# A change to a kernel

A Trainium2 kernel in raw Bass. Each change is traced through the code before it is run; then its result is given, and at the end why.

## The inputs

From the reference program:

~~~python
D_MODEL = 1024
BATCH = 1
SEQ = 256
DEPTH = 1
ATT_Q_HEADS = 8
ATT_KV_HEADS = 2
ATT_HEAD_DIM = 64
WINDOW = 128
ATT_BLOCK = 128
GLA_HEADS = 4
GLA_DK = 64
GLA_DV = 128
GLA_GATE_RANK = 16
GLA_GATE_NORMALIZER = 16.0
GLA_CHUNK = 64
N_EXPERTS = 32
TOP_K = 4
D_EXPERT = 1024
SWIGLU_LIMIT = 7.0
SWIGLU_ALPHA = 1.702
MOE_BLOCK = 128
NORM_EPS = 1e-6
ATT_WIDTH = ATT_Q_HEADS * ATT_HEAD_DIM
ATT_KV_WIDTH = ATT_KV_HEADS * ATT_HEAD_DIM
GLA_K_WIDTH = GLA_HEADS * GLA_DK
GLA_V_WIDTH = GLA_HEADS * GLA_DV
MIX_WIDTH = ATT_WIDTH + GLA_V_WIDTH
IN_SPLITS = (ATT_WIDTH, ATT_KV_WIDTH, ATT_KV_WIDTH, GLA_K_WIDTH, GLA_K_WIDTH, GLA_V_WIDTH, GLA_V_WIDTH, GLA_GATE_RANK)
IN_WIDTH = 2 * ATT_WIDTH + 2 * ATT_KV_WIDTH + 2 * GLA_K_WIDTH + 2 * GLA_V_WIDTH + GLA_GATE_RANK - ATT_WIDTH
D_FF = 2816
A_HEADS = 8
A_HEAD_DIM = 64
A_WIDTH = A_HEADS * A_HEAD_DIM
MOBA_BLOCK = 256
MOBA_TOPK = 3
Q_CHUNK = 64
G_GROUPS = 8
G_CHUNK = 128
G_WIDTH = 512
G_GROUP_DIM = G_WIDTH // G_GROUPS
def setup_inputs(seed=0):
    out = dict(first_inputs(seed))
    for name, value in second_inputs(seed + 1).items():
        if name != "x":
            out[name + "_2"] = value
    return out
def setup_inputs(seed=0):
    import zlib
    import numpy as np
    out = dict(_drawn_inputs(seed))
    spreads = {}
    factors = {'g_post_mix': 4.626,
     'g_post_ffn': 8.0,
     'g_gla_norm': 2.715,
     'sinks': 4.359,
     'b_router': 3.606,
     'b_mlp1': 7.807,
     'b_mlp2': 8.0,
     'ffn1_norm_2': 2.792,
     'mix_norm_2': 2.812,
     'gmlp_ln_g_2': 8.0,
     'gmlp_ln_b_2': 45.82,
     'gmlp_b_s_2': 3.798,
     'b_gate_2': 8.0,
     'ffn2_norm_2': 3.149}
    for name, (base, spread) in spreads.items():
        noise = np.random.default_rng([zlib.crc32(name.encode()), seed]).standard_normal(out[name].shape)
        drawn = base * np.exp(spread * noise) if base else spread * noise
        out[name] = __import__('jax').numpy.asarray(drawn.astype(out[name].dtype))
    for name, factor in factors.items():
        out[name] = (out[name] * factor).astype(out[name].dtype)
    return out
~~~

## The kernel

This version passes the check below. Parts that the changes do not touch are left out, as marked.

~~~python
from contextlib import ExitStack
import concourse.bass as bass
from concourse import mybir
ACT = mybir.ActivationFunctionType
ALU = mybir.AluOpType
F32 = mybir.dt.float32
F32R = mybir.dt.float32r
BF16 = mybir.dt.bfloat16
I32 = mybir.dt.int32
AX = mybir.AxisListType.X
D = 1024
NE = 32
EPS = 1e-6
# ... lines 14 to 19 stand in the diff
class Sem:
    def __init__(self, handle):
        self.h = handle
        self.n = 0
class Queue:
    def __init__(self, sem):
        self.sem = sem
        self.items = []
        self.seen = {}
    def wait(self, after):
        for t in after:
            if isinstance(t, list):
                self.wait(t)
            elif t is not None and self.seen.get(t[0], 0) < t[1]:
                self.seen[t[0]] = t[1]
                self.items.append(("wait", t[0].h, t[1]))
    def __call__(self, fn, *after, sig=True, sem=None, by=1):
        self.wait(after)
        s = sem or self.sem
        if sig:
            s.n += by
            self.items.append(("sig", fn, s.h, by))
        else:
            self.items.append(("op", fn))
        return (s, s.n)
    def now(self):
        return (self.sem, self.sem.n)
def play(nc, eng, name, items):
    root = nc.cur_bb
    def run(items):
        for it in items:
            if it[0] == "wait":
                eng.wait_ge(it[1], it[2])
            elif it[0] == "op":
                it[1](eng)
            elif it[0] == "sig":
                it[1](eng).then_inc(it[2], it[3])
            elif it[0] == "step":
                eng.sem_inc(it[1], it[2])
            elif it[0] == "home":
                eng.br(f"{name}_main")
                rare = [i for i in items if i[0] == "either"]
                for _, tag, _, paths, _ in rare:
                    for bound, path in paths:
                        nc.switch_bb(f"{name}_over{bound}_{tag}", parent=root)
                        run(path)
                        eng.br(f"{name}_back{tag}")
                        rare += [i for i in path if i[0] == "either"]
                nc.switch_bb(f"{name}_main", parent=root)
            elif it[0] == "skip":
                _, tag, ap, bound, body, sem, n = it
                count = eng.value_load(ap)
                eng.br_cond(count > bound, f"{name}_more{tag}", f"{name}_less{tag}")
                nc.switch_bb(f"{name}_more{tag}", parent=root)
                run(body)
                eng.br(f"{name}_done{tag}")
                nc.switch_bb(f"{name}_less{tag}", parent=root)
                eng.sem_inc(sem, n)
                eng.br(f"{name}_done{tag}")
                nc.switch_bb(f"{name}_done{tag}", parent=root)
            else:
                _, tag, ap, paths, near = it
                count = eng.value_load(ap)
                for bound, _ in paths:
                    eng.br_cond(count > bound, f"{name}_over{bound}_{tag}", f"{name}_upto{bound}_{tag}")
                    nc.switch_bb(f"{name}_upto{bound}_{tag}", parent=root)
                run(near)
# ... lines 87 to 89 left out
def seldom(queues, far_sems, ap, bound, tag, body, inline=True):
    held = [(q.items, dict(q.seen)) for q in queues]
# ... lines 92 to 95 left out
    for q, (items, seen), s, n in zip(queues, held, far_sems, n0):
# ... lines 97 to 102 left out
def either(queues, sems, far_sems, ap, tag, near, paths):
    held = [(q.items, dict(q.seen)) for q in queues]
    n0, f0 = [s.n for s in sems], [s.n for s in far_sems]
    done = []
    for bound, body in [*paths, (None, near)]:
        for q, (_, seen) in zip(queues, held):
# ... lines 109 to 112 left out
        done.append((bound, [q.items for q in queues], [s.n for s in sems], [s.n for s in far_sems]))
    assert all(d[2] == done[-1][2] for d in done)
    ends = [max(n) for n in zip(*(d[3] for d in done))]
    for i, (q, (items, seen), s) in enumerate(zip(queues, held, far_sems)):
        s.n = ends[i]
        steps = [[("step", s.h, ends[i] - d[3][i])] if ends[i] > d[3][i] else [] for d in done]
        q.items = items
        q.items.append(("either", tag, ap, [(d[0], st + d[1][i]) for d, st in zip(done[:-1], steps)],
                        steps[-1] + done[-1][1][i]))
def two_block_forward(
# ... lines 123 to 125 left out
    rowbc: bass.AP,
    b_ada: bass.AP,
    g_post: bass.AP,
    w_up: bass.AP,
    w_router: bass.AP,
    b1: bass.AP,
    w_ada: bass.AP,
    w_in: bass.AP,
    w_in_tail: bass.AP,
    w_out: bass.AP,
    w_mlp1: bass.AP,
    w_mlp2: bass.AP,
    gu1: bass.AP,
    down1: bass.AP,
    w_in2: bass.AP,
    w_gate2: bass.AP,
    w_br_a: bass.AP,
    w_br_g: bass.AP,
    w_out2: bass.AP,
    gu2: bass.AP,
    down2: bass.AP,
    spatial: bass.AP,
    b_gate2: bass.AP,
    ln2: bass.AP,
    g_final: bass.AP,
    out: bass.AP,
):
    ctx = ExitStack()
    with ctx:
        sem = lambda name: Sem(ctx.enter_context(nc.semaphore(name)))
        bank = [ctx.enter_context(nc.psum_tensor(f"bank{i}", [128, 512], F32)) for i in range(8)]
        pe, act, dve, pool, sp = (Queue(sem(n)) for n in ("pe", "act", "dve", "pool", "sp"))
        rel = sem("rel")
        far_sems = [sem(n) for n in ("far_pe", "far_act", "far_dve")]
        base = (nc.sbuf_base + 31) // 32 * 32
        end = nc.sbuf_usable_end // 32 * 32
        place = {}
        class Arena:
            def __init__(self, lo, hi):
                self.lo, self.at, self.hi = lo, lo, hi
            def __call__(self, name, shape, dt=F32):
                n = 4
                for s in shape[1:]:
                    n *= s
                t = nc.alloc_sbuf_tensor_at(name, shape, dt, offset=self.at)
                place[name] = (self.at, self.at + n)
                self.at += (n + 31) // 32 * 32
                assert self.at <= self.hi, (name, self.at - self.hi)
                return t
        keep = Arena(base, end)
        h = keep("h", [128, 2, D])
        ident = keep("ident", [128, 128])
        ones = keep("ones", [128, 128])
        amask = keep("amask", [128, 4, 128])
        iota = keep("iota", [128, 256])
        zsel = keep("zsel", [128, 64])
        colt = keep("colt", [128, 48])
        rowt = keep("rowt", [128, 168])
        sh1, a1, sh2, a2 = (keep(n, [128, 8]) for n in ("sh1", "a1", "sh2", "a2"))
        stat = keep("stat", [128, 64])
        nhalf = keep("nhalf", [128, 8])
        stat0, stat1 = (keep(n, [128, 32]) for n in ("stat0", "stat1"))
        brs = keep("brs", [128, NE])
        zero = keep("zero", [128, 64])
        near = keep.at
        z0 = near + NEAR * SLOT
        slots = [
# ... lines 193 to 210 stand in the diff
                return [chunk(src(j), s, width) for j, s in enumerate(slots_)]
            ids = []
            for j in range(n):
                if held is not None and turn[0] == chunks[held]["slot"]:
                    turn[0] = (turn[0] + 1) % NEAR
                ids.append(chunk(src(j), turn[0], width))
                turn[0] = (turn[0] + 1) % NEAR
            return ids
        ada = [None] * 3
        ada_src = lambda g: (lambda k: w_ada[k * 128 : (k + 1) * 128, g * 2048 : (g + 1) * 2048])
        ada[0] = stream(ada_src(0), 8)
        c_in_tail = stream(lambda j: w_in_tail[j], 2, 1088)
        c_in, c_out = [], []
        ada[1], ada[2] = [], []
        more = lambda ids, src, n: ids.extend(stream(lambda j, a=len(ids): src(a + j), n))
        more(c_in, lambda j: w_in[j], 4)
        more(ada[1], ada_src(1), 4)
        more(c_in, lambda j: w_in[j], 1)
        more(ada[1], ada_src(1), 4)
        more(c_in, lambda j: w_in[j], 3)
        more(ada[2], ada_src(2), 6)
        ada[2] += stream(lambda j: ada_src(2)(6 + j), 2, slots_=(5, 6))
        c_out = stream(lambda j: w_out[j], 4, slots_=(0, 1, 4, 2))
# ... lines 234 to 247 stand in the diff
        c_bg = stream(lambda j: b_gate2.to_broadcast([128, 2048]), 1)[0]
        c_gate2 = stream(lambda j: w_gate2[j], 8, held=c_bg)
        c_bra = stream(lambda j: w_br_a[j], 2, held=c_bg)
        c_brg = stream(lambda j: w_br_g[j], 2)
        c_out2 = stream(lambda j: w_out2[j], 4)
        c_gu2 = stream(lambda j: gu2[j], 22)
        c_down2 = stream(lambda j: down2[j], 11)
        def mm(o, l, r, start, stop, *after, **kw):
            kw.setdefault("sig", False)
            return pe(lambda e: e.matmul(o, l, r, start=start, stop=stop), *after, **kw)
        def tr(o, i, *after, **kw):
            kw.setdefault("sig", False)
            return pe(lambda e: e.transpose(o, i, ident[:, :]), *after, **kw)
        def af(o, i, func, *after, **kw):
            return act(lambda e: e.activation(o, i, func, **kw), *after)
        def tt(q, o, a, b, op, *after):
            return q(lambda e: e.tensor_tensor(o, a, b, op), *after)
        def ts(q, o, a, s1, op0, *after, s2=None, op1=None):
            if op1 is None:
                return q(lambda e: e.tensor_scalar(o, a, s1, None, op0=op0), *after)
            return q(lambda e: e.tensor_scalar(o, a, s1, s2, op0=op0, op1=op1), *after)
        def stt(o, a, s, b, op0, op1, *after):
            return dve(lambda e: e.scalar_tensor_tensor(o, a, s, b, op0, op1), *after)
        def cp(q, o, i, *after):
            return q(lambda e: e.tensor_copy(o, i), *after)
        def fill(q, o, v, *after):
            return q(lambda e: e.memset(o, v), *after)
        def load(q, s, dst, src, *after):
            return q(lambda e: e.dma_start(dst, src), *after, sem=s, by=16)
        free = [[] for _ in range(8)]
        first = Arena(z0, z0 + 8 * SLOT)
        qtz = first("qtz", [128, 8, 256])
        att_s1 = first("att_s1", [128, 8, 256])
        att_s0 = first("att_s0", [128, 8, 128])
        aq = first("aq", [128, 2, 512])
        s1 = first("s1", [128, 2, 512])
        gv = first("gv", [128, 2, 512])
        gq = first("gq", [128, 2, 256])
        ga = first("ga", [128, 2, 128])
        gat = first("gat", [128, 2, 128])
        gqt, gkt = (first(n, [128, 2, 256]) for n in ("gqt", "gkt"))
        kt1 = first("kt1", [128, 256])
        glog, tmp = (first(n, [128, 2, 256]) for n in ("glog", "tmp"))
        bt, diff = (first(n, [128, 2, 256]) for n in ("bt", "diff"))
        e1, e2, e3 = (first(n, [128, 2, 256]) for n in ("e1", "e2", "e3"))
        klz = first("klz", [128, 3, 256])
        qbz = first("qbz", [128, 2, 2, 256])
        wup = first("wup", [128, 256])
        tri_c = first("tri_c", [128, 128])
        suf_c = first("suf_c", [128, 128])
        rare = Arena(z0 + 8 * SLOT, moe0)
        mod = rare("mod", [128, 512])
        badat = rare("badat", [128, 512])
        gpost = rare("gpost", [128, 512])
        scp = rare("scp", [128, 8, 32])
        wsh = rare("wsh", [128, 8, NE])
        rare = Arena(z0 + 9 * SLOT, moe0)
        gg = rare("gg", [128, D])
        hf = nc.alloc_sbuf_tensor_at("hf", [128, 4, 256], F32, offset=place["gg"][0])
        bias_ada = [nc.alloc_sbuf_tensor_at("badat0", [128, 512], F32, offset=place["gg"][0]), badat]
        wl_last = rare("wl_last", [128, 1024], F32R)
        over = lambda n, first_, last_, shape, dt=F32: Arena(place[first_][0], place[last_][1])(n, shape, dt)
        b1raw = over("b1raw", "qtz", "qtz", [128, 1536])
        b1hi = over("b1hi", "att_s1", "att_s1", [128, 1536], F32R)
        xn = over("xn", "att_s1", "att_s1", [128, 2, D])
        p_t = over("p_t", "qtz", "qtz", [128, 2, 8, 128])
# ... lines 314 to 324 left out
        bias_ada.append(nc.alloc_sbuf_tensor_at("badat2", [128, 512], F32, offset=place["gg2"][0]))
        brow = later("brow", [128, 1536], F32R)
        rare = Arena(z0 + 10 * SLOT, moe0)
# ... lines 328 to 335 left out
        wrt = later("wrt", [128, 8, NE])
        tri_s = later("tri_s", [128, 128])
        s_x, s_cols, s_rows, s_ada, s_post, s_up, s_rt, s_b1 = (
            sem(n) for n in ("s_x", "s_cols", "s_rows", "s_ada", "s_post", "s_up", "s_rt", "s_b1")
        )
        s_gg, s_gg2 = sem("s_gg"), sem("s_gg2")
        for q in (pe, dve):
            q.items.append(("home",))
        t_cols = load(act, s_cols, colt[:, :], cols)
        t_x = load(act, s_x, h[:, :, :], x.rearrange("(b p) d -> p b d", p=128))
        t_zero = fill(pool, zero[:, :], 0.0)
        for g in range(3):
            t_adaz = fill(pool, bias_ada[g][:, :], 0.0)
            t_ada = load(act, s_ada, bias_ada[g][0:128:32, :], b_ada[4 * g : 4 * g + 4, :], t_adaz)
        t_postz = fill(pool, gpost[:, :], 0.0)
        t_post = load(act, s_post, gpost[0:128:32, :], g_post, t_postz)
# ... lines 352 to 393 left out
        def rsqrt_mean(col, n, width, *after):
            r = stat[:, col + n : col + 2 * n]
            t = ts(dve, r, stat[:, col : col + n], 1.0 / width, ALU.mult, *after, s2=EPS, op1=ALU.add)
            return tt(pool, r, r, nhalf[:, 0:n], ALU.pow, t, t_nh)
        def rsqrt_sum(r, first, second, *after):
            t = stt(r, first, EPS, second, ALU.add, ALU.add, *after)
            return tt(pool, r, r, nhalf[:, 0:1], ALU.pow, t, t_nh)
        pieces = []
        def add_pieces(ids, width=1024, gains=None):
            first = len(pieces)
            for i in ids:
                for j in range(2):
                    g = None
                    if gains is not None:
                        k = 2 * ((len(pieces) - first) % 4)
                        g = (gains[:, k : k + 1], gains[:, k + 1 : k + 2])
                    pieces.append({"chunk": i, "half": j, "w": width, "g": g, "ready": None, "used": None})
            return first
        split_at = [0]
        piece_gate = []
        def split_to(k):
            while split_at[0] <= min(k, len(pieces) - 1):
# ... lines 416 to 419 left out
                src = buf(p["chunk"])[:, p["half"] * w : (p["half"] + 1) * w]
                waits = [landed(p["chunk"])] + list(piece_gate)
                if n >= NPIECE:
                    assert pieces[n - NPIECE]["used"]
                    waits.append(pieces[n - NPIECE]["used"])
                if p["g"]:
                    for j, g in enumerate(p["g"]):
                        c = slice(j * w // 2, (j + 1) * w // 2)
                        th = af(hi[:, c], src[:, c], ACT.Copy, *waits, scale=g)
                        tl = stt(lo[:, c], src[:, c], g, hi[:, c].bitcast(F32), ALU.mult, ALU.subtract, th, *waits)
                else:
                    th = af(hi[:, 0:w], src, ACT.Copy, *waits)
                    tl = tt(dve, lo[:, 0:w], src, hi[:, 0:w].bitcast(F32), ALU.subtract, th, *waits)
                p["ready"] = [th, tl]
                if p["half"]:
                    chunks[p["chunk"]]["done"] = tl
# ... lines 436 to 451 left out
        def mod_group(g, b, ks=range(8)):
            for k in ks:
# ... lines 454 to 457 left out
                chunks[i]["done"] = t
# ... lines 459 to 472 left out
        def rows_out(r0, s_, *after):
            t = load(act, s_, mod_rows[r0 : r0 + 2, :], mod[32 * r0 : 32 * r0 + 64 : 32, :], *after)
            mod_read[:] = [t]
            return t
        def rows_in(dst, r0, s_, *after):
            return [load(act, s_, dst[:, 512 * g : 512 * g + 512], mod_rows[r0 + g : r0 + g + 1, :].to_broadcast([128, 512]),
                         *after) for g in range(2)][-1]
        three = lambda ap: ap[:, :].rearrange("p (k t) -> p k t", k=4)
        def evac(q, o, b, t, *after, src=None):
            i = src(bank[b]) if src else bank[b][:, 0 : o.shape[-1]]
            if q is act:
# ... lines 484 to 502 left out
        def first_products(ks):
            for k in ks:
# ... lines 505 to 508 left out
                chunks[i]["done"] = t
# ... lines 510 to 547 left out
        def turns(n, lead, before_last, alone=2):
            seq = [(j, b, NPIECE - 1) for j in range(n) for b in range(2)]
            if isinstance(lead, list):
                seq[: sum(isinstance(i, tuple) for i in lead)] = lead
# ... lines 552 to 558 left out
        def span(first, n, w, b0, xh, xl, ready, hooks=None, lead=None):
            toks = [None, None]
            for turn_ in turns(n, lead, None):
                if not isinstance(turn_, tuple):
                    turn_()
                    continue
                j, b, ahead = turn_
                if hooks and b == 0 and j in hooks:
                    split_to(first + j + NPIECE - 1)
                    hooks[j]()
                hi, lo, got = piece(first + j, ahead)
# ... lines 570 to 578 left out
                if b:
                    pieces[first + j]["used"] = t
# ... lines 581 to 706 left out
        def maxima(tb, banks, s, toks, mask, sink, st, *after):
# ... lines 708 to 718 left out
            if sink is not None:
                t = tt(dve, mx, mx, sink, ALU.max, t, t_rows)
            t_nm = ts(dve, nm, mx, -1.0, ALU.mult, t)
            if sink is not None:
                t_nm = tt(dve, es, sink, nm, ALU.add, t_nm)
            return t_nm
        def exponents(s, t_nm, sink, st):
            _, nm, es, den = (st[:, 8 * i : 8 * i + 8] for i in range(4))
            if sink is not None:
# ... lines 728 to 732 left out
        def normalised(s, t, sink, st):
            mx, _, es, den = (st[:, 8 * i : 8 * i + 8] for i in range(4))
            if sink is not None:
# ... lines 736 to 742 left out
        def columns_1():
# ... lines 744 to 747 left out
            T["wsh"] = tt(pool, wsh[:, :, :], wrt[:, :, :], sh2[:, :].unsqueeze(2).to_broadcast([128, 8, NE]), ALU.mult,
# ... lines 749 to 888 left out
        def columns_2():
# ... lines 890 to 892 left out
            T["wrt"] = tt(dve, wrt[:, :, :], wrt[:, :, :], a2[:, :].unsqueeze(2).to_broadcast([128, 8, NE]), ALU.mult,
                          T["a2"], T["wsh"])
            T["gr"] = tt(dve, mod[:, :], mod[:, :], gpost[:, :], ALU.mult, t, t_post)
        def shift_logits():
# ... lines 897 to 899 left out
            t = mm(bank[7][:, 0:NE], ones[:, :], w, True, True, t, t_ones, *free[7], sig=True)
            T["brs"] = tt(dve, brs[:, :], bank[7][:, 0:NE], brt, ALU.add, t, t_rows)
            free[7] = [T["brs"]]
        def rows(first, nk, xh, xl, ready, b_of, hooks=None, lead=None, before_last=None, alone=2):
            toks = [None, None]
            for turn_ in turns(nk, lead, before_last, alone):
                if turn_ is lead:
                    lead()
                    continue
                if turn_ is before_last:
                    before_last(toks[0])
                    continue
                k, b, ahead = turn_
                if hooks and b == 0 and k in hooks:
                    split_to(first + k)
                    hooks[k]()
                hi, lo, got = piece(first + k, ahead)
# ... lines 917 to 921 left out
                for x_, w_, g in steps:
                    bk = b_of[b][g]
                    t = mm(bank[bk][:, :], st[x_], w_[:, 512 * g : 512 * g + 512],
                           k == 0 and x_ == 0 and w_ is hi, k == nk - 1 and x_ == 1, got, ready(k, b),
                           *(free[bk] if k == 0 else ()), sig=x_ == 1 and (k == nk - 1 or g == 1 and b == 1))
                    toks[b][g] = t
                if b:
                    pieces[first + k]["used"] = t
# ... lines 930 to 950 left out
        rest = []
        t = rows(p_out, 8, mixh, mixl, lambda k, b: T["ov"] if k > 3 else [T["v1"], T["v0"]], y_of,
                 {2: linear_t, 4: shift_logits, 5: columns_2},
                 before_last=lambda t: rest.append(residual(0, t, y_of, gg, T["gg"], 16, tmp2, sqr)),
                 alone=4)
        t_h = [rest[0]()]
        for i, gate_ in enumerate((
            [T["pv"]], [T["pt1"]], [T["ov"], T["o"]], [T["pv"], T["o"]], [pieces[p_out + 3]["used"]], [t_og], [T["o"], T["r"]],
            [T["o"], T["r"]], [], [], [], [],
        )):
            slot_gate[NEAR + i] = gate_
# ... lines 962 to 965 left out
        h2t = nc.alloc_sbuf_tensor_at("h2t", [128, 8, 256], F32, offset=place["xt"][0])
# ... lines 967 to 969 left out
        sq2 = nc.alloc_sbuf_tensor_at("sq2", [128, D], F32, offset=place["oh"][0])
        u_g, u_s, u_l = (moe(n, [128, 512]) for n in ("u_g", "u_s", "u_l"))
        at = moe("at", [128, 4, 128])
        lg, rp, sel, gate, pos = (moe(n, [128, 2, NE]) for n in ("lg", "rp", "sel", "gate", "pos"))
        top8 = moe("top8", [128, 2, 8])
        cnt = moe("cnt", [1, NE], I32)
# ... lines 976 to 981 left out
        at_x = nc.alloc_sbuf_tensor_at("at_x", [128, 4, 64], F32, offset=place["xt_x"][0])
# ... lines 983 to 986 left out
        def columns_of(b):
            toks = []
            for g, bk in enumerate((2, 3)):
# ... lines 990 to 997 left out
        def logits(b, bk):
            for k in range(8):
                t = mm(bank[bk][:, 0:NE], h2t[:, k, b * 128 : b * 128 + 128], wrt[:, k, :], k == 0, k == 7,
                       t_tr[b][k // 4], T["wrt"], *free[bk], sig=k == 7)
            return t
        def chosen(b, bk, t):
            t = t_lg = stt(lg[:, b, :], bank[bk][:, 0:NE], nscale[b], brs[:, :], ALU.mult, ALU.add, t, t_ns[b], T["brs"])
# ... lines 1005 to 1023 left out
        def placed(b, bk, t):
            t_pos[b] = stt(pos[:, b, :], bank[bk][:, 0:NE], 1.0, sel[:, b, :], ALU.add, ALU.mult, t)
# ... lines 1026 to 1040 left out
        rest.append(residual(1, t[1], y_of, gg, T["gg"], 16, tmp2, sqr))
# ... lines 1042 to 1045 left out
        t_h.append(rest[1]())
        for i in (9, 10, 11):
            slot_gate[NEAR + i].append(t_h)
# ... lines 1049 to 1062 left out
        t_p0 = mm(bank[0][:, 0:NE], tri_s[:, :], sel[:, 0, :], True, True, t_sl0, t_tris, *free[0], sig=True)
        mm(bank[1][:, 0:NE], ones[:, :], sel[:, 0, :], True, False, t_ones, *free[1])
        add_nothing(2)
        t_p1 = mm(bank[1][:, 0:NE], tri_s[:, :], sel[:, 1, :], False, True, t_sl1, sig=True)
        placed(0, 0, t_p0)
        placed(1, 1, t_p1)
        mm(bank[0][:, 0:NE], ones[:, :], sel[:, 0, :], True, False, *free[0])
        t_cn = mm(bank[0][:, 0:NE], ones[:, :], sel[:, 1, :], False, True, sig=True)
        add_nothing(1)
        t_first = [[one_hot(dve, oh, 0, s_, b) for b in range(2)] for s_ in range(2)]
        slot_gate[NEAR + 8] += [T["gg2"], T["brs"]]
        t_cnt = cp(dve, cnt[:, :], bank[0][0:1, 0:NE], t_cn)
# ... lines 1075 to 1088 left out
        def weights_t(src, dst, bk, *after):
            for b in range(2):
                t = tr(bank[bk][:, b * 128 : b * 128 + 128], src[:, b, :], *after, *free[bk], sig=b == 1)
            return evac(act, flat(dst[:, :, :]), bk, t), t
        def gather(one_hot, dst, *after, ks=range(8), b0=0, at=slice(0, 128)):
            done = []
            w = at.stop - at.start
            for k in ks:
# ... lines 1097 to 1100 left out
                if k % 4 == 3:
                    for j in range(k - 3, k + 1):
                        src = bank[bk][:, (j % 4) * w : (j % 4) * w + w]
                        if k < 4:
                            t1 = af(dst[:, j, at], src, ACT.Identity, t, scale=a2[:, j : j + 1], bias=sh2[:, j : j + 1])
                        else:
                            t1 = ts(dve, dst[:, j, at], src, a2[:, j : j + 1], ALU.mult, t,
                                    s2=sh2[:, j : j + 1], op1=ALU.add)
                        done.append(t1)
                    free[bk] = [t1]
            return done
# ... lines 1112 to 1132 left out
        def transposed(X, dst, t_a):
            for j in range(4):
                t = tr(bank[X][:, 128 * j : 128 * j + 128], u_l[:, 128 * j : 128 * j + 128], t_a, *free[X], sig=j == 3)
            return evac(act, dst.rearrange("p a b -> p (a b)"), X, t), t
        def first_early(e, qs):
            n = 6 if e < NE - 1 else 8
            return [(k, q) for k in range(n) for q in qs] + [(k, q) for i in (0, 2) for k in range(n, 8) for q in qs[i : i + 2]]
        def bias_1(X, Y, sel_, t_sel_):
            for g, bk in enumerate((X, Y)):
# ... lines 1142 to 1144 left out
        def first(e, steps, X, Y, x_of, t_x_, end):
            t_x = None
            for k, j in steps:
                c = c_w1[e][k]
# ... lines 1149 to 1154 left out
                if j == 3 and end_.get("sem") is rel:
                    chunks[c]["done"] = t
            return t_x, t
        def second(e, ks, Y, t_at, end):
            for k in ks:
                c = c_w2[e][k // 2]
# ... lines 1161 to 1165 left out
                if end_.get("sem") is rel:
                    chunks[c]["done"] = t
# ... lines 1168 to 1176 left out
        def aside(fn, *args):
            held = [q.sem for q in ways]
            for q, s_ in zip(ways, far_sems):
                q.sem = s_
            out_ = fn(*args)
            for q, s_ in zip(ways, held):
                q.sem = s_
# ... lines 1184 to 1188 left out
        def first_near(e, X, sel_, x_of, t_sel_, t_x_):
            pe.wait([t_sel_, T["brow"]])
            bias_near(X, sel_, 512, 0)
            for k in range(8):
                c = c_w1[e][k]
                for j in range(4):
                    end_ = {"sem": rel, "sig": True} if j == 3 else {"sig": k == 7 and j == 1}
                    t = mm(bank[X][32 * j : 32 * j + 32, :], x_of(k)[:, 0:32], buf(c)[:, 512 * j : 512 * j + 512], False, k == 7,
                           landed(c), t_x_[k], **end_)
                chunks[c]["done"] = t
# ... lines 1199 to 1211 left out
        def second_near(e, Y, t_at):
            for k in range(8):
                c = c_w2[e][k // 2]
                for q in range(4):
                    o = (k % 2) * D + 512 * (q % 2) + 256 * (q // 2)
                    end_ = {"sem": rel, "sig": True} if k % 2 and q == 3 else {"sig": False}
                    t = mm(bank[Y][32 * q : 32 * q + 32, 0:256], at[:, k % 4, 32 * (k // 4) : 32 * (k // 4) + 32],
                           buf(c)[:, o : o + 256], False, k == 7, landed(c), t_at, **end_)
                if k % 2:
                    chunks[c]["done"] = t
            return t
        def out_near(Y, y, t):
            free[Y] = []
            for g, q in enumerate((act, dve)):
                for r in range(2):
                    o = y[0:32, 512 * g + 256 * r : 512 * g + 256 * r + 256]
                    i = bank[Y][64 * r + 32 * g : 64 * r + 32 * g + 32, 0:256]
                    if q is act:
# ... lines 1230 to 1233 left out
            return list(free[Y])
        def ask_far(e, n):
            own = lambda i: i[:, 32 * n : 32 * n + 32]
            for b in range(2):
                t_o = ts(dve, oh_x[:, b, :], own(iota), pos[:, b, e : e + 1], ALU.is_equal, far_read(), s2=nscale[b],
                         op1=ALU.mult)
            for b in range(2):
                t_w = ts(dve, ow_x[:, b, :, :], own(iota).unsqueeze(1).to_broadcast([128, 2, 32]), pos[:, b, e : e + 1],
                         ALU.is_equal, s2=gate[:, b, e : e + 1], op1=ALU.mult)
            for s_ in range(2):
                at_ = lambda h_: selt_x[:, s_, 64 * h_ : 64 * h_ + 64].rearrange("p (h j) -> p h j", h=2)
                ts(dve, at_(1 - s_), own(iota).unsqueeze(1).to_broadcast([128, 2, 32]), 0.0, ALU.mult)
# ... lines 1246 to 1273 left out
        def first_far(e, ks, FX, t_x_, end):
            for k in ks:
                c = c_w1[e][k]
# ... lines 1277 to 1292 left out
        def second_far(e, ks, FY, t_at, end):
            for k in ks:
                c = c_w2[e][k // 2]
# ... lines 1296 to 1311 left out
        def meet():
            done = [q.now() for q in ways] + [(s_, s_.n) for s_ in far_sems]
            for q in ways:
                q.wait(done)
# ... lines 1316 to 1326 left out
        def expert(e, beside):
            i, s_ = (e // 2) % 2, e % 2
            X, Y = (0, 1) if s_ == 0 else (2, 3)
            FX, FY = (2, 3) if s_ == 0 else (0, 1)
            before = list(free)
# ... lines 1332 to 1337 left out
            def near():
# ... lines 1339 to 1346 left out
            def middle():
                free[:] = before
                bias_1(X, Y, sel_, t_selt[i])
                t_x, t = first(e, steps, X, Y, x_of, t_xt[i][s_], lambda k: {"sem": rel, "sig": True})
                t_a = swiglu(X, Y, t_x, t)
                if e == NE - 1:
# ... lines 1353 to 1356 left out
                if e == NE - 1:
                    warm(3, FX)
                beside[1]()
                t = second(e, range(8), Y, t_at, lambda k: {"sem": rel, "sig": True} if k % 2 else {})
# ... lines 1361 to 1365 left out
            def far():
                free[:] = before
                aside(lambda: seldom(ways, far_sems, at_e, 96, f"{e}_3", rest_far, inline=False))
                free[FX], free[FY] = before[FX], before[FY]
                t_o, t_w, t_s_ = aside(ask_far, e, 2)
                mine, ends = lambda k: {"sem": far_pe, "sig": k == 7}, lambda k: {"sem": rel, "sig": True}
                at_ = lambda *ks: [(k, j) for k, j in steps if k in ks]
                bias_1(X, Y, sel_, t_selt[i])
                first(e, at_(0, 1, 2), X, Y, x_of, t_xt[i][s_], mine)
                t_x_, t_w = aside(gather_far, FX, FY, t_o, t_w)
                first(e, at_(3), X, Y, x_of, t_xt[i][s_], mine)
                bias_far(FX, t_s_)
                first_far(e, [0], FX, t_x_, ends)
                first(e, at_(4), X, Y, x_of, t_xt[i][s_], mine)
                first_far(e, [1, 2], FX, t_x_, ends)
                first(e, at_(5), X, Y, x_of, t_xt[i][s_], mine)
                first_far(e, [3, 4], FX, t_x_, ends)
                t_x, t = first(e, at_(6, 7), X, Y, x_of, t_xt[i][s_], mine)
                t_fx = first_far(e, [5, 6, 7], FX, t_x_, ends)
                t_a = swiglu(X, Y, t_x, t)
                if e:
                    beside[0]()
                bias_2(Y, sel_)
                t_at, t_l = transposed(X, at[:, :, :], t_a)
                if e and s_ == 0:
                    beside[1]()
                t_fa = aside(swiglu_far, FX, t_fx, t_l)
                second(e, range(4), Y, t_at, mine)
                t_fat = aside(transposed_far, FX, t_fa)
                bias_2(FY, selt_x[:, 0, :])
                ends_2 = lambda k: {"sem": rel, "sig": True} if k % 2 else {}
                second_far(e, range(2), FY, t_fat, ends_2)
                t = second(e, range(4, 8), Y, t_at, mine)
                t_f = second_far(e, range(2, 8), FY, t_fat, ends_2)
                out_of(Y, y, t)
                t_fy = aside(out_far, FY, t_f)
                if e == 0:
                    beside[0]()
                if s_ or e == 0:
                    beside[1]()
                aside(scatter_far, t_w, t_fy)
                meet()
            usual, paths = (near, [(64, far), (32, middle)]) if e < NE - 1 else (middle, [(64, far)])
            either(ways, [pe.sem, act.sem, dve.sem, rel], far_sems, at_e, f"{e}", usual, paths)
            return list(out_)
# ... lines 1411 to 1434 left out
        for p in range(NE // 2):
            if 0 < p < NE // 2 - 1:
# ... lines 1437 to 1442 left out
            t_odd = expert(2 * p + 1, [lambda h_=h_: prepare(p + 1, h_) for h_ in range(2)] if p + 1 < NE // 2 else [nothing] * 2)
            t_yp[p % 2] = t_even + t_odd
        warm(3, 0)
        t = [scatter(NE // 2 - 1, True, [b]) for b in range(2)]
# ... lines 1447 to 1451 left out
        piece_gate.append(chunks[c_w1[NE - 1][7]]["done"])
# ... lines 1453 to 1465 left out
        sqr = nc.alloc_sbuf_tensor_at("sqr2", [128, D], F32, offset=place["AL"][0])
        tmp3 = nc.alloc_sbuf_tensor_at("tmp3", [128, 2, D], F32, offset=place["AH"][0])
# ... lines 1468 to 1470 left out
        rest = residual(1, t[1], acc, gg2, T["gg2"], 16, tmp3, sqr)
        def rest_1():
            t_h[1] = rest()
# ... lines 1474 to 1489 left out
        def split_t(src, b, banks, t_src, *after):
            done = []
            for g, bk in enumerate(banks):
# ... lines 1493 to 1501 left out
                done += [[th, tl]] * 4
            return done
# ... lines 1504 to 1559 left out
        sg_scr = nc.alloc_sbuf_tensor_at("sg_scr", [128, D], F32, offset=place["gts"][0])
# ... lines 1561 to 1564 left out
        s_ln, s_sp, s_fin = (sem(n) for n in ("s_ln", "s_sp", "s_fin"))
# ... lines 1566 to 1576 left out
        sc1 = nc.alloc_sbuf_tensor_at("sc1", [128, 8, 256], F32, offset=place["zq"][0])
        mg = nc.alloc_sbuf_tensor_at("mg", [128, 2, D], F32, offset=place["zq"][0])
        zv, zu, zg = (over_a(n, [128, 2, 512]) for n in ("zv", "zu", "zg"))
        gmf = nc.alloc_sbuf_tensor_at("gmf", [128, 4, 256], F32, offset=place["zu"][0])
        sc0 = over_a("sc0", [128, 8, 128])
        qtz2 = over_a("qtz2", [128, 8, 256])
        gmh, gml = (nc.alloc_sbuf_tensor_at(n, [128, 4, 256], F32R, offset=place["qtz2"][0] + 4096 * i)
                    for i, n in enumerate(("gmh", "gml")))
        kt2 = over_a("kt2", [128, 4, 256])
        ut = nc.alloc_sbuf_tensor_at("ut", [128, 4, 256], F32, offset=place["kt2"][0])
        p_t2 = over_a("p_t2", [128, 2, 8, 128])
        atth = nc.alloc_sbuf_tensor_at("atth", [128, 4, 256], F32R, offset=place["a_f0"][0])
        t_q2z = fill(pool, qtz2[:, :, :], 0.0, t_h)
        t_wst = select(spt[:, 0:1024].rearrange("p (g i) -> p g i", g=8), [[0, 8], [1, 128]], ALU.is_ge, 0.0, 0, -1, t_spt)
        def scaled(q, o, bk, b, t, func=ACT.Copy):
            if q is act:
# ... lines 1593 to 1597 left out
        def turn4(src, banks, t_src, b_sig=True):
# ... lines 1599 to 1660 left out
        def gates(i, b0, hooks):
            t = span(p_gate2 + 4 * i, 4, 512, b0, XH2, XL2, x2_of, hooks)
            for b in range(2):
# ... lines 1664 to 1667 left out
                chunks[c_bg]["done"] = t1
# ... lines 1669 to 1699 left out
                        gi = 2 * ip + g
                        t = mm(bank[bk][64 * g : 64 * g + 64, c0 + 128 * c : c0 + 128 * c + 128],
                               zg[:, c, 64 * gi : 64 * gi + 64], spt[:, 128 * gi : 128 * gi + 128], False, c == 1,
                               T["ln"], t_wst, sig=ip % 2 == 1 and c == 1 and g == 1)
                if ip % 2:
                    s_ = slice(ip - 1, ip + 1)
                    t = tt(dve, flat(gmf[:, s_, :]), bank[bk][:, :], flat(ut[:, s_, :]), ALU.mult, t, T["ut"][bk - 2])
                    free[bk] = [t]
                    th = af(flat(gmh[:, s_, :]), flat(gmf[:, s_, :]), ACT.Copy, t)
                    tl = tt(dve, flat(gml[:, s_, :]), flat(gmf[:, s_, :]), flat(gmh[:, s_, :]).bitcast(F32), ALU.subtract, th)
                    T["gm"].append([th, tl])
        t_g = [[] for _ in range(4)]
        gates(0, 6, {0: softmax2_1, 2: spatial_gate})
        gates(1, 0, {0: turned2_1, 2: values2_1})
        gates(2, 6, {0: turned2_0, 2: values2_0})
        gates(3, 0, {})
        ya, yg = ((2, 3), (4, 5)), ((6, 7), (0, 1))
        t = rows(p_bra, 4, ktile(atth), ktile(attl), lambda k, b: [T["v1"], T["v0"]], ya,
                 hooks={i: lambda i=i: sigmoids(i) for i in range(4)})
        t_m1 = []
        for b in range(2):
            for g in range(2):
                c = slice(512 * g, 512 * g + 512)
                t1 = tt(dve, mg[:, b, c], bank[ya[b][g]][:, :], gts[:, b, c], ALU.mult, t[b][g], t_g[g][b])
                free[ya[b][g]] = [t1]
                t_m1.append(t1)
        def merge(b, t):
            t_m = []
            for g in range(2):
                c, c2 = slice(512 * g, 512 * g + 512), slice(D + 512 * g, D + 512 * g + 512)
                t1 = tt(dve, gts[:, b, c2], bank[yg[b][g]][:, :], gts[:, b, c2], ALU.mult, t[g], t_g[2 + g][b])
                free[yg[b][g]] = [t1]
                t_m.append(tt(dve, mg[:, b, c], mg[:, b, c], gts[:, b, c2], ALU.add, t1, t_m1))
            return t_m
        def first_merged(t):
            split_to(p_out2)
            split_first(mg, (2, 3), t)
        t = rows(p_brg, 4, ktile(gmh), ktile(gml), lambda k, b: T["gm"][k // 2], yg,
                 before_last=lambda t: first_merged(merge(0, t)), alone=4)
        t_mg = merge(1, t[1])
        t_h = [None, None]
        def first_done(t):
            t_h[0] = add_to_h(0, t, yg, 1.0)
            split_first(h, (2, 3), t_h[0])
        t = rows(p_out2, 8, ktile(XH2), ktile(XL2), x2_of, yg, lead=lambda: split_second(mg, (4, 5), lambda: t_mg),
                 before_last=first_done)
        t_h[1] = add_to_h(1, t[1], yg, 1.0)
        s_out = sem("s_out")
        def last_scale(b, t_h):
            at_ = lambda i: stat2[:, 12 + 4 * b + i : 13 + 4 * b + i]
            t = act.now()
            for g in range(2):
                c = slice(512 * g, 512 * g + 512)
                t = af(sg_scr[:, c], h[:, b, c], ACT.Square, t_h[b][g], None if g else t, scale=D**-0.5, accum_out=at_(g))
            return rsqrt_sum(at_(3), at_(0), at_(1), t)
        def last_rows(b, t_r):
            for g in range(2):
                c = slice(512 * g, 512 * g + 512)
                t = stt(h[:, b, c], h[:, b, c], stat2[:, 15 + 4 * b : 16 + 4 * b], gfin[:, c], ALU.mult, ALU.mult, t_r,
                        t_gfin)
                load(sp, s_out, out[128 * b : 128 * b + 128, c], h[:, b, c], t)
        t_h = ffn(p_gu2, p_down2, t_h, 8, lambda t_h: last_rows(0, last_scale(0, t_h)), alone=4)
        last_rows(1, last_scale(1, t_h))
        tail = [("wait", s_out.h, s_out.n)]
        tail += [("wait", q.h, q.n) for q in (pe.sem, act.sem, dve.sem, pool.sem)]
        tail += [("wait", q.h, q.n) for q in (s_x, s_cols, s_rows, s_ada, s_post, s_up, s_rt, s_b1) if q.n]
# ... lines 1766 to 1779 stand in the diff
        with nc.Block() as block:
            @block.sync
            def _(e):
                play(nc, e, "sp_streamer", streamer.items)
                play(nc, e, "sp_sp", sp.items)
                play(nc, e, "sp_tail", tail)
            @block.scalar
            def _(e):
                play(nc, e, "act", act.items)
            @block.vector
            def _(e):
                play(nc, e, "dve", dve.items)
            @block.gpsimd
            def _(e):
                play(nc, e, "pool", pool.items)
            @block.tensor
            def _(e):
                play(nc, e, "pe", pe.items)
def layout(i):
    import numpy as np
    f = {n: np.asarray(a) for n, a in i.items()}
    zeros = lambda *s: np.zeros(s, np.float32)
    col = lambda v: v.reshape(8, 128).T
    cat = np.concatenate
    a = {}
    a["x"] = f["x"][0]
    a["cols"] = cat([col(f[n].reshape(-1)) for n in ("c", "g_pre_mix", "g_pre_ffn", "ffn1_norm_2", "mix_norm_2", "ffn2_norm_2")], 1)
    a["rowbc"] = cat([f["g_gla_norm"][0], f["b_router"][0], f["sinks"][0]])[None]
    a["b_ada"] = f["b_ada"][0].reshape(12, 512)
    a["g_post"] = cat([f["g_post_mix"][0].reshape(2, 512), f["g_post_ffn"][0].reshape(2, 512)])
    a["w_up"] = cat([f["w_gla_gate_up"][0], f["b_gla_gate"], zeros(111, 256)])
    a["w_router"] = f["w_router"][0].reshape(8, 128, 32).transpose(1, 0, 2)
    b1 = f["b_mlp1"][0].reshape(32, 2, 512, 2).transpose(1, 0, 3, 2).reshape(64, 1024)
    b1 = cat([b1, f["b_mlp2"][0].reshape(32, 2, 512).transpose(1, 0, 2).reshape(64, 512)], 1)
    a["b1"] = cat([b1, b1])
    a["w_ada"] = f["w_ada"][0]
    heads = [0, 4, 1, 5, 2, 6, 3, 7]
    w = f["w_in"][0]
    aq = w[:, :512].reshape(1024, 8, 64)[:, heads].reshape(1024, 512)
    ak, av, gq, gk, gv, gg, ga = np.split(w[:, 512:], np.cumsum([128, 128, 256, 256, 512, 512]), 1)
    halves = lambda m: m.reshape(2, 4, 128, -1).transpose(0, 2, 1, 3).reshape(2, 128, -1)
    a["w_in"] = cat([halves(m) for m in (cat([ak, av, gk], 1), aq, gv, gg)])
    a["w_in_tail"] = halves(cat([gq, ga], 1))
    w = f["w_out"][0]
# ... lines 1824 to 1831 stand in the diff
        a["down" + n] = pairs(f[f"ffn{n}_w_down_2"][0])
    spans = lambda m: cat([halves(m[:, c : c + 512]) for c in range(0, m.shape[1], 512)])
    w = f["w_in_2"][0]
    a["w_in2"] = spans(cat([w[:, :1024], w[:, 1536:], w[:, 1024:1536]], 1))
    a["w_gate2"] = spans(f["w_gate_2"][0])
    a["w_br_a"] = pairs(f["w_branch_attn_2"][0])
    a["w_br_g"] = pairs(f["w_branch_gmlp_2"][0])
    a["w_out2"] = pairs(f["w_out_2"][0])
    bs = f["gmlp_b_s_2"][0]
    a["spatial"] = cat(
        [f["gmlp_w_s_2"][0].transpose(2, 0, 1).reshape(128, 1024), cat([cat([bs, bs], 1), zeros(120, 256)])], 1
    )
    a["b_gate2"] = f["b_gate_2"]
    a["ln2"] = cat([f["gmlp_ln_g_2"], f["gmlp_ln_b_2"]], 1)
    a["g_final"] = f["final_norm_2"][None]
    return {n: np.ascontiguousarray(v) for n, v in a.items()}
_OUT = (256, 1024)
def kernel(**inputs):
    import concourse.bacc as bacc
    import numpy as np
    from concourse.bass_utils import run_bass_kernel_spmd
    nc = bacc.Bacc("TRN2", target_bir_lowering=False, num_devices=1)
    arrays = layout(inputs)
    args = {}
    for name, a in arrays.items():
        args[name] = nc.dram_tensor(name, a.shape, mybir.dt.from_np(a.dtype), kind="ExternalInput").ap()
    args["out"] = nc.dram_tensor("out", _OUT, F32, kind="ExternalOutput").ap()
    two_block_forward(nc, **args)
    r = run_bass_kernel_spmd(nc, [arrays], core_ids=[0])
    return np.asarray(r.results[0]["out"]).reshape(1, 256, 1024)
~~~

## The check

Each version is built for the chip and then run in the instruction-level simulator with its race detector on. The run must end, and the outputs must be finite and agree with the reference within bounds. A version can fail by a data race, a semaphore race, a deadlock, NaN or inf, wrong values, a read of memory that it has not written, or a refusal by the build. The simulator fills memory that was never written with NaN and refuses most reads of bytes that still belong to an earlier tile. The race detector takes semaphore waits and drains, with what follows from them, as order. Queue order serves between TensorE's matmuls and transposes, except in the row-tile case below; on another engine it does not order a compute instruction's write after an earlier compute instruction's read, whatever the distance. It also counts as data races, when nothing orders them, two engines on one PSUM bank and 32-partition quadrant, reads included; two matmuls from different row tiles of one tiling mode into one bank and quadrant; and two Pool instructions in which different Q7 cores both read or both write the same 16 partitions, the cores being counted from each operand's start partition. A wait on an engine's compute instruction covers its earlier compute instructions. Most reads of SBUF or PSUM bytes last written under another tensor's name are refused, padding included.

## Change 1, to the kernel above

~~~diff
--- before.py
+++ after.py
@@ -14,6 +14,7 @@
 SLOT = 8192
 NEAR = 7
 NSLOT = 19
+LONE = 9
 NPIECE = 4
 NEG = -1.0e30
 FAR = 3.0e38
@@ -193,18 +194,29 @@
             nc.alloc_sbuf_tensor_at(f"slot{i}", [128, 2048], F32, offset=near + i * SLOT) for i in range(NSLOT)
         ]
         moe0 = near + NSLOT * SLOT
+        both = {
+            i: nc.alloc_sbuf_tensor_at(f"slots{i}", [128, 4096], F32, offset=near + i * SLOT)
+            for i in [*range(NEAR, NSLOT, 2), 1, 3, 5]
+        }
         slot_sem = [sem(f"slot{i}") for i in range(NSLOT)]
         chunks = []
         slot_gate = [[] for _ in range(NSLOT)]
         def chunk(src, slot, width=2048):
-            chunks.append({"src": src, "slot": slot, "w": width, "done": None})
+            chunks.append({"src": src, "slot": slot, "sem": slot, "w": width, "done": None})
             return len(chunks) - 1
+        def two_chunks(src, slot):
+            first = chunk(src, slot, 4096)
+            chunks.append({"src": None, "slot": slot + 1, "sem": slot, "w": 2048, "done": None})
+            return [first, first + 1]
         extras = {}
         def landed(i):
-            s = chunks[i]["slot"]
-            return (slot_sem[s], 16 * sum(c["slot"] == s for c in chunks[: i + 1]))
+            s = chunks[i]["sem"]
+            return (slot_sem[s], 16 * sum(c["sem"] == s and c["src"] is not None for c in chunks[: i + 1]))
         def buf(i):
-            return slots[chunks[i]["slot"]]
+            c = chunks[i]
+            if c["w"] == 4096:
+                return both[c["slot"]][:, 0:2048]
+            return slots[c["slot"]] if c["src"] is not None else both[c["sem"]][:, 2048:4096]
         turn = [0]
         def stream(src, n, width=2048, held=None, slots_=None):
             if slots_ is not None:
@@ -234,14 +246,21 @@
         far = lambda *i: [NEAR + j for j in i]
         order = [3, 5] + far(1) + [6] + far(0) + [0] + far(3, 6, 7) + [1] + far(5, 2) + [4] + far(4) + [2] + far(9, 10, 11, 8)
         assert sorted(order) == list(range(NSLOT))
-        cut = (12 * NE - 12) % NSLOT
-        rest = order[cut:] + order[:cut]
-        order = (order * NE)[: 12 * NE - 12] + far(0, 1, 2, 3, 9, 10, 11, 8, 6, 7, 5, 4)
+        singles = order * NE
+        last_singles = far(*range(12))
+        ring = [*range(NEAR, NSLOT, 2), 1, 3, 5]
+        pairs = (ring * NE)[-6 * (NE - 1 - LONE) :]
         c_w1, c_w2 = [], []
         for e in range(NE):
-            c_w1.append([chunk(w_mlp1[e, j], order[12 * e + j]) for j in range(8)])
-            c_w2.append([chunk(w_mlp2[e, j], order[12 * e + 8 + j]) for j in range(4)])
-        turn[0] = [i for i in rest if i < NEAR][0]
+            if LONE <= e < NE - 1:
+                ids = [two_chunks(w[e, j], pairs.pop(0)) for w, n in ((w_mlp1, 4), (w_mlp2, 2)) for j in range(n)]
+                ids = [i for two in ids for i in two]
+            else:
+                src = [w[e, j // 2][:, j % 2 * 2048 : j % 2 * 2048 + 2048] for w, n in ((w_mlp1, 8), (w_mlp2, 4)) for j in range(n)]
+                ids = [chunk(i, singles[12 * e + j] if e < LONE else last_singles[j]) for j, i in enumerate(src)]
+            c_w1.append(ids[:8])
+            c_w2.append(ids[8:])
+        turn[0] = 0
         c_gu1 = stream(lambda j: gu1[j], 22)
         c_down1 = stream(lambda j: down1[j], 11)
         c_in2 = stream(lambda j: w_in2[j], 10)
@@ -1766,14 +1785,19 @@
         streamer = Queue(sp.sem)
         held = [None] * NSLOT
         for i, c in enumerate(chunks):
+            if c["src"] is None:
+                continue
             s = c["slot"]
-            if held[s] is not None and chunks[held[s]]["done"] is None:
+            own = range(s, s + c["w"] // 2048) if c["w"] > 2048 else [s]
+            if any(held[j] is not None and chunks[held[j]]["done"] is None for j in own):
                 break
-            waits = [chunks[held[s]]["done"]] if held[s] is not None else list(slot_gate[s])
-            load(streamer, slot_sem[s], slots[s][:, 0 : c["w"]], c["src"], *waits)
+            waits = [[chunks[held[j]]["done"]] if held[j] is not None else list(slot_gate[j]) for j in own]
+            dst = slots[s][:, 0 : c["w"]] if len(own) == 1 else both[s][:, :]
+            load(streamer, slot_sem[s], dst, c["src"], *waits)
             for x_sem, dst, src, after in extras.get(i, ()):
                 load(streamer, x_sem, dst, src, *after)
-            held[s] = i
+            for n, j in enumerate(own):
+                held[j] = i + n
         tail.append(("wait", rel.h, rel.n))
         tail += [("wait", q[0].h, 16) for i_, l in extras.items() if i_ <= i for q in l]
         tail += [("wait", q.h, q.n) for q in slot_sem if q.n]
@@ -1824,8 +1848,8 @@
     w = cat([w[:512].reshape(8, 64, 1024)[heads].reshape(512, 1024), w[512:]])
     pairs = lambda m: m.reshape(-1, 2, 128, 1024).transpose(0, 2, 1, 3).reshape(-1, 128, 2048)
     a["w_out"] = pairs(w)
-    a["w_mlp1"] = f["w_mlp1"][0].reshape(32, 8, 128, 1024, 2).transpose(0, 1, 2, 4, 3).reshape(32, 8, 128, 2048)
-    a["w_mlp2"] = f["w_mlp2"][0].reshape(32, 4, 2, 128, 1024).transpose(0, 1, 3, 2, 4).reshape(32, 4, 128, 2048)
+    a["w_mlp1"] = f["w_mlp1"][0].reshape(32, 4, 2, 128, 1024, 2).transpose(0, 1, 3, 2, 5, 4).reshape(32, 4, 128, 4096)
+    a["w_mlp2"] = f["w_mlp2"][0].reshape(32, 2, 4, 128, 1024).transpose(0, 1, 3, 2, 4).reshape(32, 2, 128, 4096)
     for n in "12":
         g, u = (f[f"ffn{n}_w_{k}_2"][0].reshape(2, 4, 128, 11, 1, 256) for k in ("gate", "up"))
         a["gu" + n] = cat([g, u], 4).transpose(3, 0, 2, 1, 4, 5).reshape(22, 128, 2048)
~~~

### Trace

1. Hunks in order.
 - Constants: `LONE = 9` is new.
 - Slot setup: new tensors `slots{i}`, each 16384 bytes, over slots i and i+1 for i in 7, 9, 11, 13, 15, 17, 1, 3, 5. Chunks get a `"sem"` field, `two_chunks` makes a pair, and `landed` and `buf` follow it.
 - Expert order: experts 0 to 8 load single chunks as before, 9 to 30 load pairs on a ring, 31 loads singles in slots 7 to 18. `turn[0]` becomes 0.
 - Streamer: skips `src is None`, waits for both slots of a pair, writes `both[s]`, and sets `held` for both.
 - `layout`: `w_mlp1` becomes (32, 4, 128, 4096) and `w_mlp2` becomes (32, 2, 128, 4096).

2. Address range and names. The tensor at i = 17 ends at near + 19*8192, which is `moe0`. i = 5 ends at near + 7*8192, which is `z0`. No bytes outside the slots are added. The name "slots1" differs from "slot1", so there is no clash. Closed.

3. Layout values. Previously `w_mlp1[e, k]` was [128, 2 x 1024] for row group k. Now `reshape(32, 4, 2, 128, 1024, 2).transpose(0, 1, 3, 2, 5, 4)` gives, per j and partition, half, parity, column. Columns 0:2048 are row group 2j and 2048:4096 are 2j+1. For `w_mlp2`, `reshape(32, 2, 4, 128, 1024)` with transpose (0, 1, 3, 2, 4) puts row groups 4j to 4j+3 in one row. The first 2048 columns are the old chunk 2j, the rest the old chunk 2j+1. Singles read `w[e, j // 2][:, j % 2 * 2048 : ...]`, with j = 0..7 over 4 rows and j = 0..3 over 2 rows. These are the old chunks. Closed.

4. Chunk identifiers. For e = 9, `two_chunks` returns [first, first + 1]; flattened, six pairs give 12 ids, `ids[:8]` for w1 and `ids[8:]` for w2, in row order. `c_w1[e][k]` and `c_w2[e][k // 2]` keep their meaning. Is `pairs` the right length? 6 * (31 - 9) = 132, and experts 9 to 30 pop 22 * 6 = 132. Closed.

5. Ring positions. `ring * NE` has 288 entries; the last 132 start at index 156, and 156 mod 9 = 3, so slot 13. Expert 9 takes 13, 15, 17, 1, 3, 5. Expert 10 takes 7, 9, 11, 13, 15, 17. The middle case expert 20 starts at 66 entries further, (3 + 66) mod 9 = 6, slot 1: 1, 3, 5, 7, 9, 11. Expert 29 takes 1, 3, 5, 7, 9, 11 and expert 30 takes 13, 15, 17, 1, 3, 5. Expert 31's singles 7..12 follow expert 29's pairs and 13..18 follow expert 30's.

6. First use of a slot. Singles up to index 107 walk `order` five times and 13 more, the old sequence. The first uses, with the printed `slot_gate` entries, are therefore unaltered. Every slot has a holder by expert 9, so no pair meets an unset `held`. Closed.

7. Semaphore counts. Could a pair's second half wait on a value never reached or met too early? The second half has `"sem": slot` and `src` None, and `landed` counts only entries with `c["sem"] == s and c["src"] is not None` up to it. It yields the same token as the first half, and the load is `load(streamer, slot_sem[s], ...)` with 16 per DMA. Slot 14 as second half leaves `slot_sem[14]` alone; expert 31's single in slot 14 then raises it by 16, and `landed` counts that with earlier slot-14 singles only. Full multiples of 16 are what a DMA wait needs, as the Trainium skill's page "DMA: Bandwidth & Descriptors" states.

8. Two DMAs on one semaphore at once? A later load on slot s waits for `chunks[held[s]]["done"]`, a PE matmul that itself waited for `landed`. The earlier DMA has raised its full 16 before the later one is issued. For a pair, `waits` collects both slots in `own`. For a single on slot 8 after pair 7, `held[8] = i + 1`, whose readers waited on `slot_sem[7]` in full. So WAR and WAW are ordered by semaphore. Closed by `held[j] = i + n`.

9. Does each half get a `done`? `first` sets `chunks[c]["done"] = t` at j == 3 and `second` sets it per c; `first_near` and `second_near` do likewise, with c distinct per half. Thus `any(... is None)` does not break on those. `Queue.wait` recurses into lists, so the nested `waits` is legal.

10. Do branches disturb the release values? `either` asserts equal `rel` ends, and each chunk's `rel` increment is issued in k order in the printed near and far bodies. A pair simply waits for two such values, the larger deciding. Closed.

11. Names of bytes read. For a pair, `buf` returns `both[c["slot"]][:, 0:2048]` or `both[c["sem"]][:, 2048:4096]`; the DMA wrote `both[s][:, :]`. For singles both sides use `slots[...]`. `c_in_tail` with width 1088 gives `own = [s]` and goes to `slots`. No mixed name.

12. Deadlock. The streamer is in order, and each pair waits only on chunks earlier in the list. Those are consumed by PE in expert order, whose loads precede. Expert 30's pair at 13 waits for expert 28's or an earlier holder, never a later one. `turn[0] = 0` sends gu1 chunk 0 to slot 0, last held by a single of expert 8 or earlier, and chunks 1..6 to slots freed by expert 30. After 22 + 11 + 10 = 43 chunks, `c_bg` takes slot 1. gate2 takes 2, 3, 4, 5, 6, 0, 2, 3; the branches take 4, 5 and 6, 0; out2 begins at slot 1. Before, the turn started at 2: the same sequence rotated, so the `held=c_bg` skips fall alike. Closed.

13. Expert 31 moved. Formerly w1 lay in far 0..3 and 8..11 with w2 in far 4..7; now w1 is in far 0..7 and w2 in far 8..11. `piece_gate.append(chunks[c_w1[NE - 1][7]]["done"])` covers w1 only, while `wl_last` sits in far 9 and is a likely piece buffer. Can a split overwrite w2 early? Splits under that gate are appended to ACT and DVE after `expert(31)`. There `out_of(Y, y, t)` takes `second`'s last token, and the printed sibling `out_near` evacuates on both `act` and `dve`. If `out_of` uses both, each engine has waited for the last w2 matmul before any split, and such a wait covers earlier PE instructions. The body of `out_of` is left out, as are lines 1447 to 1451 and 1453 to 1465.

14. Dropped side loads. The `continue` skips `extras.get(i)` for second halves. Keys of `extras` are left out, so no fault can be established. The tail still waits for every `slot_sem` with a nonzero count.

15. DMA legality. A pair moves 128 partitions of one contiguous 16 KiB row, equal shapes on both sides, far from the descriptor limit in the same DMA page. Single sources have a row step of 4096 elements and contiguous 8 KiB runs. Closed.

16. Weighing. No printed line leads to a failure. The riskiest new access is the pair DMA over slots with two holders; `waits` over `own`, with `held[j] = i + n`, closes it. The remaining doubt is expert 31's w2 in far 8..11 against later tensors there, which evacuation waits appear to cover. The forecast is a pass.

Verdict before the run: it passes the check (chance of passing: 84 in 100).

### Result

The version passed the check. It also gave the right result on a Trainium2 chip.

## Why change 1 passed

A near version read memory that it had not written, or went out of bounds:

~~~text
RuntimeError: Attempt to read data for sbuf tensor slot13_80 (id: 37) accessed memory that's potentially conflicting with
  - slots13_89 (line 198, 
~~~

From that version to this one:

~~~diff
--- before.py
+++ after.py
@@ -214,5 +214,8 @@
             return (slot_sem[s], 16 * sum(c["sem"] == s and c["src"] is not None for c in chunks[: i + 1]))
         def buf(i):
-            return slots[chunks[i]["slot"]]
+            c = chunks[i]
+            if c["w"] == 4096:
+                return both[c["slot"]][:, 0:2048]
+            return slots[c["slot"]] if c["src"] is not None else both[c["sem"]][:, 2048:4096]
         turn = [0]
         def stream(src, n, width=2048, held=None, slots_=None):
~~~

The likeliest place to break was the tensor name under which a pair is read. The streamer writes a pair through `both[s][:, :]`, tensor `slots13` for slot 13, while singles are written through `slots[s]`. The new `buf` matches this. A chunk with `c["w"] == 4096` returns `both[c["slot"]][:, 0:2048]`, and its partner, with `src` None, returns `both[c["sem"]][:, 2048:4096]`. Any other chunk returns `slots[c["slot"]]`.

The near version kept `return slots[chunks[i]["slot"]]`. Expert 9's first pair lies at slot 13: the 132 pairs start at index 156 of the ring, and 156 mod 9 is 3. Its DMA wrote `slots13` and its reader asked for `slot13`. The message names that pair, `slot13_80` against `slots13_89`. The deciding rule is the check's: most reads of SBUF or PSUM bytes last written under another tensor's name are refused, and this matmul's read is one of them.

`slot13` and columns 0:2048 of `slots13` have the same offset, so on a chip the near version would likely read the right bytes (not run).

The count also holds. `landed` counts only entries with a source and the same `sem`, so both halves wait for the one DMA's 16. Reuse waits for every slot in `own`, and `held[j] = i + n` records both halves.

The trace in hindsight. Step 11 decided it: writer and reader share a tensor name for pairs and for singles, which the near version lacked for pairs.

Step 12 has one false number: "Before, the turn started at 2". `cut` was 372 mod 19 = 11, `order[11:]` begins 9, 4, and the first entry below `NEAR` is 4. The old `c_bg` slot was then 5, against 1 now, so the claim of a rotated sequence still holds.

Step 8 is too wide in calling every `done` a PE matmul. For chunks split into pieces it is the DVE subtract `tl`, which also waits for `landed`, so the step's conclusion stands.

Step 13 rested on the omitted `out_of` body and omitted lines around `piece_gate`. Step 14 rested on the omitted keys of `extras`. Steps 8 to 10 rested partly on omitted bodies of `first`, `second` and the far functions. The pass settles those doubts in the simulator for the branches that the run took, and the correct chip result agrees.

To carry over. When loads are merged into a wider tensor laid over existing slots, check that every reader uses the tensor name that the DMA wrote, and that both halves count the one DMA's semaphore.
